# A change to a kernel

A Trainium2 kernel in raw Bass. Each change is traced through the code before it is run; then its result is given, and at the end why.

## The inputs

From the reference program:

~~~python
D_MODEL = 1024
BATCH = 1
SEQ = 1024
DEPTH = 2
DEC_BATCH = 8
DEC_SEQ = 1
PAST_LEN = 4096
PAGE_SIZE = 128
N_AB = (DEPTH + 1) // 2
N_C = DEPTH // 2
SB_HEADS = 8
SB_HEAD_DIM = 64
SB_WIDTH = SB_HEADS * SB_HEAD_DIM
SB_BLOCK = 128
SB_LOGIT_BIAS_INIT = -8.0
GDN_HEADS = 4
GDN_DK = 128
GDN_DV = 128
GDN_WIDTH = GDN_HEADS * GDN_DV
GDN_CONV_DIM = GDN_HEADS * (2 * GDN_DK + GDN_DV)
CONV_W = 4
GDN_CHUNK = 64
AB_SIZES = (SB_WIDTH, SB_WIDTH, SB_WIDTH, SB_WIDTH, GDN_CONV_DIM, GDN_WIDTH, GDN_HEADS, GDN_HEADS)
AB_IN = 4 * SB_WIDTH + GDN_CONV_DIM + GDN_WIDTH + 2 * GDN_HEADS
AB_OUT = SB_WIDTH + GDN_WIDTH
RET_HEADS = 4
RET_DK = D_MODEL // RET_HEADS
RET_DV = 2 * D_MODEL // RET_HEADS
RET_WIDTH = RET_HEADS * RET_DV
RET_CHUNK = 128
ROPE_BASE = 10000.0
C_SIZES = (RET_HEADS * RET_DK, RET_HEADS * RET_DK, RET_WIDTH, RET_WIDTH)
C_IN = 2 * RET_HEADS * RET_DK + 2 * RET_WIDTH
MEM_LEN = 256
XA_HEADS = 4
XA_HEAD_DIM = D_MODEL // XA_HEADS
NORM_EPS = 1e-6
~~~

The reference program's inputs, by name, type and shape:

~~~text
x_prompt: float32 [1, 1024, 1024]
x_sample: float32 [8, 1, 1024]
mem_prompt: float32 [1, 256, 1024]
cache_sb_k: float32 [1, 320, 128, 8, 64]
cache_sb_v: float32 [1, 320, 128, 8, 64]
state_gdn: float32 [1, 8, 4, 128, 128]
state_gdn_conv: float32 [1, 8, 3, 1536]
state_ret: float32 [1, 8, 4, 256, 512]
cache_mem_k: float32 [2, 8, 256, 4, 256]
cache_mem_v: float32 [2, 8, 256, 4, 256]
page_table: int32 [8, 32]
norm_mix_g: float32 [2, 1024]
norm_xa_g: float32 [2, 1024]
w_in_ab: float32 [1, 1024, 4104]
sb_logit_bias: float32 [1, 8]
conv_w_gdn: float32 [1, 4, 1536]
gdn_a_log: float32 [1, 4]
gdn_dt_bias: float32 [1, 4]
gdn_norm_g: float32 [1, 128]
w_out_ab: float32 [1, 1024, 1024]
w_in_c: float32 [1, 1024, 6144]
ret_norm_g: float32 [1, 512]
w_out_c: float32 [1, 2048, 1024]
xa_wq: float32 [2, 1024, 1024]
xa_wk: float32 [2, 1024, 1024]
xa_wv: float32 [2, 1024, 1024]
xa_wo: float32 [2, 1024, 1024]
norm_final_g: float32 [1024]
~~~

## The kernel

This version passes the check below. Parts that the changes do not touch are left out, as marked.

~~~python
import concourse.bass as bass
import numpy as np
from concourse import mybir
from contextlib import ExitStack
D = 1024
T = 1024
S = 8
NT = T + S
MEM = 256
PAST_PAGES = 32
PAGE = 128
N_PHYS = 320
# ... lines 13 to 16 left out
KT = D // 128
NCH = 3
CH = NT // NCH
# ... lines 20 to 24 left out
AB_Q, AB_K, AB_GATES, AB_V, AB_QKV = 0, 4, 8, 9, 13
AB_Z = 25
# ... lines 27 to 65 left out
    pos = np.concatenate([np.arange(T), np.full(S, PAST_PAGES * PAGE)]).astype(np.float32)
# ... lines 67 to 84 left out
    def semaphore(self, name):
        s = self.nc.alloc_semaphore(name)
        self.used = (*self.used, s)
        return s
    def recycle(self, most=100):
        if len(self.used) > most:
            self.nc.all_engine_barrier()
            self.nc.clear_and_free_semaphores(list(self.used))
            self.nc.all_engine_barrier()
            self.used = ()
# ... lines 95 to 109 left out
def dram_tile(ap, t):
    return ap[bass.ds(t, 1)].rearrange("o p n -> (o p) n")
def inverse_root_mean(act, k, r, sum_banks, sum_done, log_done, r_done):
    act.wait_ge(sum_done, 1)
    act.activation(r[:, :].rearrange("p (c n) -> p c n", c=NCH), sum_banks, k.AF.Ln, bias=k.c("eps"),
                   scale=1.0 / D).then_inc(log_done, 1)
    act.wait_ge(log_done, 1)
    act.activation(r[:, :], r[:, :], k.AF.Exp, scale=-0.5).then_inc(r_done, 1)
def linear(k, w, w0, n_tiles, hi, lo, load=None, norm=None, fresh=None, funcs=(), out=None, resid=None, sumsq=False,
           beside=None):
    k.recycle()
    nc, ALU, AF, f32, f32r, ps = k.nc, k.ALU, k.AF, k.f32, k.f32r, k.ps
    SLOTS = 4
    SUM_BANK = 3
    with ExitStack() as ctx:
        def sb(name, shape, dt=f32):
            return ctx.enter_context(nc.sbuf_tensor(k.name(name), shape, dt))
        def one(name):
            return k.semaphore(k.name(name))
        def sem(name, n=2):
            return [one(f"{name}{u}") for u in range(n)]
        raw = sb("w_raw", [128, 2, KT * 128])
        w_hi = sb("w_hi", [128, 2, KT * 128], f32r)
        w_lo = sb("w_lo", [128, 2, KT * 128], f32r)
        stage = sb("stage", [128, 2, NT]) if resid is None else None
        loaded, hi_done, lo_done = sem("w_loaded"), sem("w_hi_done"), sem("w_lo_done")
        mm_done, evac_done, stored = sem("mm_done"), sem("evac_done"), sem("stored")
        n_y = SLOTS if load else 2
        y = sb("in_raw", [128, n_y, NT])
        y_in = sem("y_in", SLOTS)
        y_done, x_hi_done, x_lo_done = one("y_done"), one("x_hi_done"), one("x_lo_done")
        if norm:
            rstd = sb("rstd", [128, NT])
            sum_done, log_done, r_done = one("sum_done"), one("log_done"), one("rstd_done")
        if sumsq or fresh:
            sq = sb("sq", [128, 2, NT])
            sq_done, add_done = sem("sq_done"), one("add_done")
# ... lines 147 to 154 left out
        block = ctx.enter_context(nc.Block())
        @block.sync
        def _(sp):
            def store(i, u):
                sp.wait_ge(evac_done[u], i + 1)
                sp.dma_start(dram_tile(out, 2 * i + u), stage[:, u, :]).then_inc(stored[u], 16)
# ... lines 161 to 212 left out
            def scaled(kt):
                if kt >= 2:
                    dve.wait_ge(x_lo_done, kt - 1)
                g = norm[0][:, norm[1] + kt:norm[1] + kt + 1]
                dve.scalar_tensor_tensor(y[:, kt % 2, :], k.x[:, kt, :], g, rstd[:, :], ALU.mult,
                                         ALU.mult).then_inc(y_done, 1)
# ... lines 219 to 233 left out
            def _(pool):
                beside(pool, stored)
        if resid is None:
            @block.vector
            def _(dve):
                def body(i, first, us):
                    for u in us:
                        split_hi(dve, dve.tensor_copy, i, u, first)
                        split_lo(dve, i, u)
                seq(dve, n_tiles, body, lambda: input_low(dve))
            @block.scalar
            def _(act):
                def evacuate(i, u, first, func):
                    act.wait_ge(mm_done[u], i + 1)
                    if not first:
                        act.wait_ge(stored[u], 16 * i)
                    act.activation(stage[:, u, :].rearrange("p (c n) -> p c n", c=NCH), acc(u),
                                   func).then_inc(evac_done[u], 1)
# ... lines 252 to 270 left out
                def square(i, u):
                    act.wait_ge(evac_done[u], i + 1)
                    t = 2 * i + u
                    act.activation(sq[:, u, :], resid[:, bass.ds(t, 1), :].rearrange("p o n -> p (o n)"),
                                   AF.Square).then_inc(sq_done[u], 1)
# ... lines 276 to 288 left out
            def _(pool):
                def body(i, first, us):
                    for u in us:
                        split_lo(pool, i, u)
                seq(pool, n_tiles, body)
# ... lines 294 to 311 left out
            def product(u, kt, c):
                o, a, b = ps[:, 3 * u + c, 0:CH], kt * 128, kt * 128 + 128
                h, l = hi[:, kt, c * CH:c * CH + CH], lo[:, kt, c * CH:c * CH + CH]
                pe.matmul(o, w_hi[:, u, a:b], h, start=(kt == 0), stop=False)
                pe.matmul(o, w_hi[:, u, a:b], l, start=False, stop=False)
                return pe.matmul(o, w_lo[:, u, a:b], h, start=False, stop=(kt == KT - 1))
# ... lines 318 to 346 left out
def final_norm(k, g, g_col, out):
    k.recycle()
    nc, ALU, f32, ps = k.nc, k.ALU, k.f32, k.ps
    SLOTS = 4
    with ExitStack() as ctx:
        def sb(name, shape):
            return ctx.enter_context(nc.sbuf_tensor(k.name(name), shape, f32))
        rstd = sb("rstd", [128, NT])
        y = sb("y", [128, SLOTS, NT])
        sum_done, log_done, r_done, y_done = (k.semaphore(k.name(n)) for n in ("sum_done", "log_done", "r_done", "y_done"))
        stored = [k.semaphore(k.name(f"stored{u}")) for u in range(SLOTS)]
        block = ctx.enter_context(nc.Block())
        @block.scalar
        def _(act):
            act.preload_act_table_set("natural_log_exp_and_others")
            inverse_root_mean(act, k, rstd, ps[:, 0:NCH, 0:CH], sum_done, log_done, r_done)
        @block.tensor
        def _(pe):
            for c in range(NCH):
                last = pe.matmul(ps[:, c, 0:CH], k.c("ones"), k.sumsq[:, c * CH:c * CH + CH], start=True, stop=True)
            last.then_inc(sum_done, 1)
        @block.vector
        def _(dve):
            dve.wait_ge(r_done, 1)
            for kt in range(KT):
                if kt >= SLOTS:
                    dve.wait_ge(stored[kt % SLOTS], 16 * (kt // SLOTS))
                dve.scalar_tensor_tensor(y[:, kt % SLOTS, :], k.x[:, kt, :], g[:, g_col + kt:g_col + kt + 1], rstd[:, :],
                                         ALU.mult, ALU.mult).then_inc(y_done, 1)
        @block.sync
        def _(sp):
            for kt in range(KT):
                sp.wait_ge(y_done, kt + 1)
# ... lines 380 to 412 stand in the diff
    nc, ALU, AF, f32, f32r, ps = k.nc, k.ALU, k.AF, k.f32, k.f32r, k.ps
# ... lines 414 to 418 left out
    NZ = 6
    ZB, OB = 0, NZ
# ... lines 421 to 424 left out
        _, c, i = SB_STEPS[t % NS]
# ... lines 426 to 428 left out
    with ExitStack() as ctx:
        def sb(name, shape, dt=f32):
            return ctx.enter_context(nc.sbuf_tensor(k.name(name), shape, dt))
        def sem(name):
            return k.semaphore(k.name(name))
        raw = sb("kq_raw", [128, 2, 2, T])
# ... lines 435 to 451 left out
        z_done, zc_done, e_done, l_done, sp_done, hi_done, lo_done = (
            sem(x) for x in ("z", "zc", "e", "l", "sp", "sp_hi", "sp_lo"))
        acc_done, sum_done, a_done, av_done, og_done, stored, zeroed, copied = (
            sem(x) for x in ("acc", "sum", "a", "av", "og", "stored", "zeroed", "copied"))
        block = ctx.enter_context(nc.Block())
# ... lines 457 to 468 left out
            def store(p):
                sp.dma_start(dram_tile(og, p)[:, 0:T], gated[:, :]).then_inc(stored, 16)
# ... lines 471 to 596 left out
            def low(p, t):
                n0 = n0_of(t)
                dve.wait_ge(hi_done, NS * p + t + 1)
                dve.tensor_tensor(sp_lo[:, t % 3, n0:512], sp_[:, t % 3, n0:512], sp_hi[:, t % 3, n0:512].bitcast(f32),
                                  ALU.subtract).then_inc(lo_done, 1)
# ... lines 602 to 658 left out
            def high(p, t, first):
                n0 = n0_of(t)
                act.wait_ge(sp_done, NS * p + t + 1)
                if t >= 3 or not first:
                    act.wait_ge(sum_done, NS * p + t - 2)
                act.copy(sp_hi[:, t % 3, n0:512], sp_[:, t % 3, n0:512]).then_inc(hi_done, 1)
# ... lines 665 to 701 left out
        def _(pool):
            pool.memset(zeros[:, :], 0.0).then_inc(zeroed, 1)
            pool.wait_ge(zeroed, 1)
            def body(p, first, last):
                for s in range(NS):
# ... lines 707 to 714 left out
                    if n0 < n1:
                        last_op = pool.tensor_tensor(acc_new[:, n0:n0 + 128], sp_new[:, n0:n0 + 128], zeros[:, :], ALU.add)
                    if not top[s]:
                        pool.wait_ge(acc_done, NA * p + accs(s))
# ... lines 719 to 728 stand in the diff
    NJ = NP // G
# ... lines 730 to 745 stand in the diff
        qbc = sb("q_rows", [128, S, 512])
        kp, vp = sb("k_pages", [128, 2, G * 512]), sb("v_pages", [128, 2, G * 512])
        prod = sb("prod", [128, G * 512])
        z, zc, sp_ = sb("z", [128, W]), sb("zc", [128, W]), sb("softplus", [128, W])
        suf = sb("suffix", [128, 2, W])
        a = sb("a", [128, W])
        om = sb("masked", [128, 512])
# ... lines 753 to 776 stand in the diff
        def pages(eng, cache, dst, sem_, s, j):
            for g in range(G):
                page = eng.value_load(pt[0:1, bass.ds(s * NP + j * G + g, 1)], min_val=0, max_val=N_PHYS - 1)
                eng.dma_start(dst[:, j % 2, g * 512:(g + 1) * 512], dram_tile(cache, page)).then_inc(sem_[j % 2], 16)
        @block.gpsimd
        def _(pool):
            pool.wait_ge(setup, 48)
            def step(s, first):
                for j in range(NJ):
                    if not (first and j < 2):
                        pool.wait_ge(pv_done, NJ * s + j - 1)
                    pages(pool, cache_v, vp, v_in, s, j)
            loop(pool, S, step)
        @block.sync
        def _(sp):
            sp.dma_start(pt[:, :], page_table).then_inc(setup, 16)
            sp.dma_start(bias_all[:, :], bias.broadcast_to((128, SBH))).then_inc(setup, 16)
            sp.dma_start(qs[:, :, :], ab[AB_Q:AB_Q + 4, :, T:NT].rearrange("t p n -> p t n")).then_inc(setup, 16)
# ... lines 795 to 822 stand in the diff
            sp.wait_ge(os_done, S)
            sp.wait_ge(stored[2], 16 * S)
            sp.dma_start(gate[:, :, :], ab[AB_Z:AB_Z + 4, :, T:NT].rearrange("t p n -> p t n")).then_inc(gate_in, 16)
            sp.wait_ge(gated_done, 1)
            sp.dma_start(og[0:4, :, T:NT].rearrange("t p n -> p t n"), gated[:, :, :]).then_inc(og_stored, 16)
            sp.wait_ge(og_stored, 16)
        @block.vector
        def _(dve):
            v3 = lambda x: x.rearrange("p (n h) -> p n h", h=SBH)
            v4 = lambda x: x.rearrange("p (g n) -> p g n", g=G)
            def split(s, first, pos):
                _, _, slot = W_ORDER[pos]
                dve.wait_ge(loaded[pos], 16 * (s + 1))
                v = at(s, first, pos, back(SLOT, pos))
                if v is not None:
# ... lines 838 to 846 stand in the diff
                if not (first and j == 0):
                    dve.wait_ge(red_done, NJ * s + j)
                dve.tensor_tensor(v4(prod[:, :]), v4(kp[:, j % 2, :]),
                                  qbc[:, bass.ds(s, 1), :].broadcast_to((128, G, 512)), ALU.mult).then_inc(prod_done, 1)
# ... lines 851 to 855 left out
            def sums(s, first):
# ... lines 857 to 869 left out
                src = sp_[:, :]
                for n in range(5):
                    sh = SBH << n
                    dst = suf[:, n % 2, :]
# ... lines 874 to 877 left out
                    src = dst
            def exponent(s):
                dve.wait_ge(sum_done, s + 1)
                dve.tensor_tensor(zc[:, :], z[:, :], ps[:, SUMB, 0:W], ALU.add).then_inc(t_done, 1)
            def mask(s, first):
                dve.wait_ge(pv_done, NJ * s + NJ)
                if not first:
# ... lines 885 to 896 stand in the diff
            dve.wait_ge(setup, 48)
# ... lines 898 to 902 left out
            sums(0, True)
# ... lines 904 to 911 stand in the diff
                    sums(s + 1, False)
# ... lines 913 to 920 left out
        def _(act):
# ... lines 922 to 924 left out
            def softplus(s):
# ... lines 926 to 928 left out
                act.activation(zc[:, :], zc[:, :], AF.Ln, bias=k.c("ones")[:, 0:1]).then_inc(l_done, 1)
            def weights(s, first):
                act.wait_ge(t_done, s + 1)
                if not first:
                    act.wait_ge(pv_done, NJ * s)
# ... lines 934 to 940 stand in the diff
                act.wait_ge(mm_done, NPOS * s + pos + 1)
# ... lines 942 to 961 stand in the diff
                    act.wait_ge(early_stored[n % 3], 16 * (n // 3))
                act.copy(stage[:, n % 3, :].rearrange("p (c n) -> p c n", c=NCH),
                         ps[:, 3 * (n % 2):3 * (n % 2) + 3, 0:CH]).then_inc(early_evac, 1)
                act.wait_ge(early_evac, n + 1)
                act.dma_start(ab[early0 + n], stage[:, n % 3, :]).then_inc(early_stored[n % 3], 16)
            softplus(0)
            weights(0, True)
            def step(s, first, last=False):
                for pos in range(NPOS):
                    evacuate(s, first, pos)
                if not last:
                    softplus(s + 1)
                    weights(s + 1, False)
                column(s)
            loop(act, S - 1, step)
# ... lines 977 to 984 stand in the diff
            for s in range(S):
# ... lines 986 to 999 left out
            def product(slot, bank, mov, chunks, width):
                for c in range(chunks):
                    o = ps[:, bank + c, 0:width]
                    for kt in range(KT):
                        x, y = kt * 128, kt * 128 + 128
                        h, l = mov[0][:, kt, c * width:c * width + width], mov[1][:, kt, c * width:c * width + width]
                        pe.matmul(o, w_hi[:, slot, x:y], h, start=(kt == 0), stop=False)
                        pe.matmul(o, w_hi[:, slot, x:y], l, start=False, stop=False)
# ... lines 1008 to 1025 stand in the diff
                    if not first:
                        pe.wait_ge(om_done, s)
                pe.wait_ge(v_in[j % 2], 64 * (NJ // 2 * s + j // 2 + 1))
                for g in range(G):
                    last = pe.matmul(ps[32 * g:32 * g + 32, OB, :], a[:, j * 32:j * 32 + 32],
                                     vp[:, j % 2, g * 512:(g + 1) * 512], start=(j == 0), stop=(j == NJ - 1))
                last.then_inc(pv_done, 1)
# ... lines 1033 to 1039 stand in the diff
            for n in range(NE):
                pe.wait_ge(early_lo, n + 1)
                if n >= 2:
                    pe.wait_ge(early_evac, n - 1)
                product(n % 3, 3 * (n % 2), (hi, lo), NCH, CH).then_inc(early_mm, 1)
            pe.wait_ge(early_evac, NE)
# ... lines 1046 to 1053 stand in the diff
                if not first:
                    pe.wait_ge(os_done, s)
# ... lines 1056 to 1058 left out
def gdn_front(k, ab, conv, conv_w, conv_buf, conv_s):
    k.recycle()
    nc, ALU, AF, f32, ps = k.nc, k.ALU, k.AF, k.f32, k.ps
    N, NQK, TAPS, GROUP = 3 * GH, 2 * GH, 4, 2
    OUTS = 4
    HALVES = T // 512
    with ExitStack() as ctx:
        def sb(name, shape):
            return ctx.enter_context(nc.sbuf_tensor(k.name(name), shape, f32))
        def sem(name):
            return k.semaphore(k.name(name))
# ... lines 1070 to 1075 left out
        y = sb("silu", [128, N, NT])
        tail = sb("conv_tail", [128, N, S, TAPS - 1])
        r, out = sb("l2_r", [128, 2, NT]), sb("l2_out", [128, OUTS, NT])
        x_in = [sem(f"x_in{g}") for g in range(N // GROUP)]
        small_in, zeroed, diag_done, chain, conv_done, pe_conv_done, chain_s, tail_done = (
            sem(n) for n in ("small_in", "zeroed", "diag", "chain", "conv", "pe_conv", "chain_s", "tail"))
        silu_done, silu_v_done, silu_s_done, sq_done, ss_done, log_done, r_done, y_done, v_stored, tail_stored = (
            sem(n) for n in ("silu", "silu_v", "silu_s", "sq", "ss", "log", "r", "y", "v_st", "tail_st"))
        stored = [sem(f"st{u}") for u in range(OUTS)]
        block = ctx.enter_context(nc.Block())
# ... lines 1086 to 1206 left out
def gdn(k, ab, conv, og, gains, a_log, dt_bias, state_in, state_p, state_s):
    nc, ALU, AF, f32, ps = k.nc, k.ALU, k.AF, k.f32, k.ps
    NG = NCK * GH
    NP = 2 * GH
    with ExitStack() as ctx:
        def sb(name, shape):
            return ctx.enter_context(nc.sbuf_tensor(k.name(name), shape, f32))
# ... lines 1214 to 1217 left out
        with nc.sbuf_tensor(k.name("gc_rows"), [128, NG, 128], f32) as gc_rows:
# ... lines 1219 to 1222 left out
def gdn_gates(k, ab, a_log, dt_bias, beta, cols, gs, gc_rows):
    k.recycle()
    nc, ALU, AF, f32, ps = k.nc, k.ALU, k.AF, k.f32, k.ps
    NG, NTT = NCK * GH, NCK + 1
    with ExitStack() as ctx:
        def sb(name, shape):
            return ctx.enter_context(nc.sbuf_tensor(k.name(name), shape, f32))
        def sem(name):
            return k.semaphore(k.name(name))
        raw = sb("gates_raw", [8, NT])
# ... lines 1233 to 1241 left out
            sem(n) for n in ("loaded", "zeroed", "transposed", "gt", "x", "clip", "e", "u", "ru", "rest", "rest2",
                             "ln", "log1p", "sp", "al", "g", "sums", "row", "row_copied", "c0", "c1", "c2", "c3",
                             "c1b", "beta", "eg", "sel", "sel_sum", "gs"))
        block = ctx.enter_context(nc.Block())
# ... lines 1246 to 1248 left out
        def _(sp):
            sp.dma_start(raw[:, :], ab[AB_GATES][0:8, :]).then_inc(loaded, 16)
            sp.dma_start(al[:, :], a_log.broadcast_to((128, GH))).then_inc(loaded, 16)
            sp.dma_start(db[:, :], dt_bias.broadcast_to((128, GH))).then_inc(loaded, 16)
        @block.gpsimd
        def _(pool):
            pool.memset(gt[:, NCK, :], 0.0).then_inc(zeroed, 1)
# ... lines 1256 to 1339 left out
    nc, ALU, AF, f32, ps = k.nc, k.ALU, k.AF, k.f32, k.ps
# ... lines 1341 to 1343 left out
        def sb(name, shape):
            return ctx.enter_context(nc.sbuf_tensor(k.name(name), shape, f32))
        def sem(name):
            return k.semaphore(k.name(name))
# ... lines 1348 to 1353 left out
        loaded, col_done, diff_done, clip_done, exp_done, dec_done = (
            sem(n) for n in ("loaded", "col", "diff", "clip", "exp", "dec"))
# ... lines 1356 to 1359 left out
            sem(n) for n in ("kt", "vt", "kbed", "kd", "vbd", "w", "u", "wc", "uc", "er", "qe"))
# ... lines 1361 to 1366 left out
        def bank(b, j):
            return ps[:, 2 * b + j // 4, j % 4 * 128:j % 4 * 128 + 128]
# ... lines 1369 to 1383 left out
        block = ctx.enter_context(nc.Block())
# ... lines 1385 to 1529 left out
    nc, ALU, AF, f32, ps = k.nc, k.ALU, k.AF, k.f32, k.ps
    assert NCK == 2 * GH
    with ExitStack() as ctx:
        def sb(name, shape):
            return ctx.enter_context(nc.sbuf_tensor(k.name(name), shape, f32))
        def sem(name):
            return k.semaphore(k.name(name))
# ... lines 1537 to 1540 left out
        sq, r, y, out = (sb(n, [128, 2, GH, 128]) for n in ("gn_sq", "gn_r", "gn_y", "gn_out"))
        st = sb("sample_states", [128, GH, S, 128])
# ... lines 1543 to 1546 left out
        sq_done, ss_done, log_done, r_done, y_done, out_done = (sem(n) for n in ("sq", "ss", "log", "r", "y", "out"))
# ... lines 1548 to 1558 left out
        block = ctx.enter_context(nc.Block())
# ... lines 1560 to 1726 left out
    nc, ALU, AF, f32, ps = k.nc, k.ALU, k.AF, k.f32, k.ps
# ... lines 1728 to 1740 left out
        def sb(name, shape):
            return ctx.enter_context(nc.sbuf_tensor(k.name(name), shape, f32))
        def sem(name):
            return k.semaphore(k.name(name))
# ... lines 1745 to 1751 left out
        head_in, stored = ([sem(f"{n}{u}") for u in range(2)] for n in ("head_in", "stored"))
# ... lines 1753 to 1761 left out
        om = sb("xs_masked", [2 * NR, HALF])
# ... lines 1763 to 1768 left out
        block = ctx.enter_context(nc.Block())
# ... lines 1770 to 1786 left out
            def store(n):
                sp.wait_ge(oc_done, n + 1)
                sp.dma_start(og[2 * (n // PER):2 * (n // PER) + 2, :, BT * (n % PER):BT * (n % PER) + BT]
                             .rearrange("t p n -> p t n"), o[:, n % 2]).then_inc(stored[n % 2], 16)
# ... lines 1791 to 1922 left out
            def weights(n):
                dve.wait_ge(e_done, NB * (n + 1))
                dve.reciprocal(rs[:, n % 2, :], sm[:, n % 2, :]).then_inc(rs_done, 1)
                dve.wait_ge(rs_done, n + 1)
                dve.tensor_tensor(p[:, n % 2], p[:, n % 2], rs[:, n % 2, :, None].broadcast_to((128, NB, MEM)),
                                  ALU.mult).then_inc(p_done, 1)
# ... lines 1929 to 2012 left out
    def sb(name):
        return ctx.enter_context(k.nc.sbuf_tensor(k.name(name), [128, 2, NT], k.f32))
    return sb("rope"), sb("rot_x"), sb("rot_t"), sb("ret_q"), sb("ret_k")
def rotate(k, pool, cc, h, cs, x, t, q, kk, before=None):
    ALU = k.ALU
    x_in, parts, done = (k.semaphore(k.name(n)) for n in ("rot_in", "rot_products", "rotated"))
    n = 0
    for j, (t0, dst) in enumerate(((C_Q, q), (C_K, kk))):
# ... lines 2021 to 2052 left out
    nc, ALU, AF, f32, ps = k.nc, k.ALU, k.AF, k.f32, k.ps
# ... lines 2054 to 2058 left out
        def sb(name, shape):
            return ctx.enter_context(nc.sbuf_tensor(k.name(name), shape, f32))
        def sem(name):
            return k.semaphore(k.name(name))
# ... lines 2063 to 2070 left out
        sq, y, out = (sb(n, [128, 2, DV, 128]) for n in ("ret_sq", "ret_y", "ret_out"))
# ... lines 2072 to 2081 left out
        sq_done, ss_done, log_done, r_done, y_done, out_done = (sem(n) for n in ("sq", "ss", "log", "r", "y", "out"))
        ks_done, rows_done, scaled, new_done, so_done = (sem(n) for n in ("ks", "rows", "scaled", "new", "so"))
# ... lines 2084 to 2090 left out
        block = ctx.enter_context(nc.Block())
# ... lines 2092 to 2314 left out
            def _(pool):
                pool.wait_ge(o_done, 1)
                rotate(k, pool, cc, h + 1, *rotation)
# ... lines 2318 to 2327 left out
G_MIX, G_XA, G_FINAL, G_GDN, G_RET, G_W = 0, 16, 32, 40, 41, 45
def trunk_program(nc, ins, outs, upto=99):
# ... lines 2330 to 2334 left out
    def name(x):
        count[0] += 1
        return f"{x}_{count[0]}"
    k.name = name
    with ExitStack() as ctx:
        def scratch(n, shape):
            return nc.dram_tensor(n, shape, f32, kind="Internal").ap()
        ab = scratch("ab", (AB_TILES, 128, NT))
        cc = scratch("cc", (C_TILES, 128, NT))
        og = scratch("og", (16, 128, NT))
        xq = scratch("xq", (KT, 128, NT))
        conv = scratch("conv", (12, 128, NT))
        k.ps = ctx.enter_context(nc.psum_tensor("ps", [128, 8, 512], f32))
        consts = ctx.enter_context(nc.sbuf_tensor("consts_sb", [128, CONST_W], f32))
        sb_mask = ctx.enter_context(nc.sbuf_tensor("sb_mask_sb", [128, 128], f32))
        gains = ctx.enter_context(nc.sbuf_tensor("gains_sb", [128, G_W], f32))
        k.sb_mask = sb_mask
        k.c = lambda n: consts[:, CONST[n][0]:CONST[n][1]]
        def halves(tokens):
            hi = nc.sbuf_tensor(name("in_hi"), [128, KT, tokens], k.f32r)
# ... lines 2355 to 2370 stand in the diff
            return
        sb_prompt(k, ab, og, ins["sb_bias"], [
            (x[:, :, :], ins["x_t"].rearrange("t p n -> p t n")),
            (outs["sb_k_t"], ab[AB_K:AB_K + 4]), (outs["sb_v_t"], ab[AB_V:AB_V + 4]),
# ... lines 2375 to 2381 left out
        def project_out(w, w0, tile0, sumsq=True):
# ... lines 2383 to 2396 left out
        with ExitStack() as stack:
            tiles = rotary_tiles(k, stack)
            a, b = halves(NT)
            with a as hi, b as lo:
                linear(k, ins["w_c"], 0, C_TILES, hi, lo, norm=(gains, G_MIX + KT),
                       funcs=((C_PLAIN, AF.Copy), (C_TILES - C_PLAIN, AF.Silu)), out=cc,
# ... lines 2403 to 2427 left out
    ins = {n: nc.dram_tensor(f"in_{n}", arrays[n].shape, mybir.dt.from_np(arrays[n].dtype), kind="ExternalInput").ap()
           for n in INPUTS}
    outs = {n: nc.dram_tensor(f"out_{n}", shape, mybir.dt.float32, kind="ExternalOutput").ap()
            for n, shape in OUTPUTS.items()}
# ... lines 2432 to 2442 left out
    a["x_t"] = to_tiles(np.concatenate([i["x_prompt"][0], i["x_sample"][:, 0]], axis=0))
    a["mem_t"] = to_tiles(i["mem_prompt"][0])
# ... lines 2445 to 2449 left out
    a["w_ab"] = weight_tiles(np.concatenate([q, kk, gates, v, qkv, z, gz], axis=1))
# ... lines 2451 to 2455 left out
    a["w_mem"] = np.concatenate([weight_tiles(x) for l in range(2) for x in (i["xa_wk"][l], i["xa_wv"][l])], axis=0)
# ... lines 2457 to 2475 left out
    mem = [from_tiles(got["mem_kv_t"][8 * j:8 * j + 8]) for j in range(4)]
# ... lines 2477 to 2486 left out
~~~

## The check

Each version is built for the chip and then run in the instruction-level simulator with its race detector on. The run must end, and the outputs must be finite and agree with the reference within bounds. A version can fail by a data race, a semaphore race, a deadlock, NaN or inf, wrong values, a read of memory that it has not written, or a refusal by the build. The simulator fills memory that was never written with NaN and refuses most reads of bytes that still belong to an earlier tile.

## Change 1, to the kernel above

~~~diff
--- before.py
+++ after.py
@@ -380,33 +380,6 @@
                 sp.dma_start(out[kt], y[:, kt % SLOTS, :]).then_inc(stored[kt % SLOTS], 16)
             for u in range(SLOTS):
                 sp.wait_ge(stored[u], 16 * (KT // SLOTS))
-def load_split(k, src, src0, hi, lo, tokens):
-    k.recycle()
-    nc, ALU, f32 = k.nc, k.ALU, k.f32
-    SLOTS = 4
-    with ExitStack() as ctx:
-        y = ctx.enter_context(nc.sbuf_tensor(k.name("in_raw"), [128, SLOTS, tokens], f32))
-        loaded = [k.semaphore(k.name(f"loaded{u}")) for u in range(SLOTS)]
-        hi_done = k.semaphore(k.name("hi_done"))
-        lo_done = k.semaphore(k.name("lo_done"))
-        block = ctx.enter_context(nc.Block())
-        @block.sync
-        def _(sp):
-            for kt in range(KT):
-                if kt >= SLOTS:
-                    sp.wait_ge(lo_done, kt - SLOTS + 1)
-                sp.dma_start(y[:, kt % SLOTS, :], src[src0 + kt]).then_inc(loaded[kt % SLOTS], 16)
-        @block.scalar
-        def _(act):
-            for kt in range(KT):
-                act.wait_ge(loaded[kt % SLOTS], 16 * (kt // SLOTS + 1))
-                act.copy(hi[:, kt, :], y[:, kt % SLOTS, :]).then_inc(hi_done, 1)
-        @block.vector
-        def _(dve):
-            for kt in range(KT):
-                dve.wait_ge(hi_done, kt + 1)
-                dve.tensor_tensor(lo[:, kt, :], y[:, kt % SLOTS, :], hi[:, kt, :].bitcast(f32),
-                                  ALU.subtract).then_inc(lo_done, 1)
 SB_STEPS = [(u, c, i) for u in range(2) for c in range(2) for i in range(4 * c + 3, -1, -1)]
 def sb_prompt(k, ab, og, bias, copies):
     k.recycle()
@@ -719,10 +692,181 @@
                         last_op = pool.tensor_tensor(acc_new[:, n1:512], acc_old[:, n1:512], sp_new[:, n1:512], ALU.add)
                     last_op.then_inc(acc_done, 1)
             pairs(pool, body)
-W_PLAIN, W_SILU, W_MEM = 2, 1, 4
-W_ORDER = (("plain", 0, 0), ("mem", 0, 1), ("plain", 1, 2), ("mem", 1, 0), ("silu", 0, 1), ("mem", 2, 2),
-           ("mem", 3, 1))
-def weave(k, early0, w_ab, hi, lo, ab, w_mem, m_hi, m_lo, mem_kv, og, cache_k, cache_v, page_table, bias):
+HEAD_MEM, HEAD_Q = 32, 4
+HEAD_ORDER = tuple(("mem", n) for n in range(24)) + tuple(("q", n) for n in range(HEAD_Q)) + tuple(
+    ("mem", n) for n in range(24, HEAD_MEM))
+def head(k, x_t, mem_t, tables, w_ab, w_mem, gains, g_col, hi, lo, ab, mem_kv):
+    k.recycle()
+    nc, ALU, AF, f32, f32r, ps = k.nc, k.ALU, k.AF, k.f32, k.f32r, k.ps
+    N = len(HEAD_ORDER)
+    RAW, W, ST = 3, 3, 2
+    SUMS_AT, NORM_AT = 12, 14
+    SUM_BANK, M_BANK = 3, 6
+    first_q = HEAD_ORDER.index(("q", 0))
+    with ExitStack() as ctx:
+        def sb(name, shape, dt=f32):
+            return ctx.enter_context(nc.sbuf_tensor(k.name(name), shape, dt))
+        def sem(name):
+            return k.semaphore(k.name(name))
+        x = sb("layer0_in", [128, KT, NT])
+        mem, m_hi, m_lo = sb("mem_raw", [128, KT, MEM]), sb("mem_hi", [128, KT, MEM], f32r), sb("mem_lo", [128, KT, MEM], f32r)
+        raw = sb("hd_raw", [128, RAW, KT * 128])
+        w_hi, w_lo = sb("hd_hi", [128, W, KT * 128], f32r), sb("hd_lo", [128, W, KT * 128], f32r)
+        m_stage, stage = sb("hd_mem_stage", [128, ST, MEM]), sb("hd_stage", [128, ST, NT])
+        sq, sumsq, rstd, y = sb("sq", [128, 2, NT]), sb("sumsq", [128, NT]), sb("rstd", [128, NT]), sb("in_raw", [128, 2, NT])
+        mem_in, tables_in, mem_hi_done, mem_lo_done = (sem(n) for n in ("mem_in", "tables_in", "mem_hi", "mem_lo"))
+        x_in = [sem(f"x_in{kt}") for kt in range(KT)]
+        loaded = [sem(f"hd_loaded{u}") for u in range(RAW)]
+        hi_done, lo_done, mm_done, evac_done = sem("hd_hi"), sem("hd_lo"), sem("hd_mm"), sem("hd_evac")
+        m_stored = [sem(f"hd_mst{u}") for u in range(ST)]
+        q_stored = [sem(f"hd_qst{u}") for u in range(ST)]
+        sq_done, add_done, sum_done, log_done, r_done, y_done, x_hi_done, x_lo_done = (
+            sem(n) for n in ("sq", "add", "sum", "log", "rstd", "y", "x_hi", "x_lo"))
+        block = ctx.enter_context(nc.Block())
+        def bank(n):
+            kind, t = HEAD_ORDER[n]
+            return ps[:, M_BANK + t % 2, 0:MEM] if kind == "mem" else ps[:, 3 * (t % 2):3 * (t % 2) + NCH, 0:CH]
+        def same_bank(n):
+            kind, t = HEAD_ORDER[n]
+            return HEAD_ORDER.index((kind, t - 2)) if t >= 2 else None
+        @block.sync
+        def _(sp):
+            def weights(n):
+                kind, t = HEAD_ORDER[n]
+                if n >= RAW:
+                    sp.wait_ge(lo_done, n - RAW + 1)
+                sp.dma_start(raw[:, n % RAW, :], w_mem[t] if kind == "mem" else w_ab[AB_Q + t]).then_inc(loaded[n % RAW], 16)
+            def store(n):
+                kind, t = HEAD_ORDER[n]
+                sp.wait_ge(evac_done, n + 1)
+                if kind == "mem":
+                    sp.dma_start(mem_kv[t], m_stage[:, t % ST, :]).then_inc(m_stored[t % ST], 16)
+                else:
+                    sp.dma_start(ab[AB_Q + t], stage[:, t % ST, :]).then_inc(q_stored[t % ST], 16)
+            sp.dma_start(mem[:, :, :], mem_t.rearrange("t p n -> p t n")).then_inc(mem_in, 16)
+            for n in range(RAW):
+                weights(n)
+            for kt in range(KT):
+                sp.dma_start(x[:, kt, :], x_t[kt]).then_inc(x_in[kt], 16)
+                if kt == 0:
+                    for dst, src in tables:
+                        sp.dma_start(dst, src).then_inc(tables_in, 16)
+            for n in range(N):
+                if n + RAW < N:
+                    weights(n + RAW)
+                if n >= 1:
+                    store(n - 1)
+            store(N - 1)
+            for u in range(ST):
+                sp.wait_ge(m_stored[u], 16 * (HEAD_MEM // ST))
+                sp.wait_ge(q_stored[u], 16 * (HEAD_Q // ST))
+        @block.scalar
+        def _(act):
+            def high(n):
+                act.wait_ge(loaded[n % RAW], 16 * (n // RAW + 1))
+                if n >= W:
+                    act.wait_ge(mm_done, n - W + 1)
+                act.copy(w_hi[:, n % W, :], raw[:, n % RAW, :]).then_inc(hi_done, 1)
+            def square(kt):
+                act.wait_ge(x_in[kt], 16)
+                if kt >= 2:
+                    act.wait_ge(add_done, kt)
+                act.activation(sq[:, kt % 2, :], x[:, kt, :], AF.Square).then_inc(sq_done, 1)
+            def evacuate(n):
+                kind, t = HEAD_ORDER[n]
+                act.wait_ge(mm_done, n + 1)
+                if t >= ST:
+                    act.wait_ge((m_stored if kind == "mem" else q_stored)[t % ST], 16 * (t // ST))
+                if kind == "mem":
+                    act.copy(m_stage[:, t % ST, :], bank(n)).then_inc(evac_done, 1)
+                else:
+                    act.copy(stage[:, t % ST, :].rearrange("p (c n) -> p c n", c=NCH), bank(n)).then_inc(evac_done, 1)
+            act.preload_act_table_set("natural_log_exp_and_others")
+            act.wait_ge(mem_in, 16)
+            act.copy(m_hi[:, :, :], mem[:, :, :]).then_inc(mem_hi_done, 1)
+            high(0)
+            high(1)
+            for n in range(N):
+                if n + 2 < N:
+                    high(n + 2)
+                if 2 <= n < 2 + KT:
+                    square(n - 2)
+                if n == NORM_AT - 1:
+                    inverse_root_mean(act, k, rstd, ps[:, SUM_BANK:SUM_BANK + NCH, 0:CH], sum_done, log_done, r_done)
+                if NORM_AT <= n < NORM_AT + KT:
+                    kt = n - NORM_AT
+                    act.wait_ge(y_done, kt + 1)
+                    act.copy(hi[:, kt, :], y[:, kt % 2, :]).then_inc(x_hi_done, 1)
+                evacuate(n)
+        @block.vector
+        def _(dve):
+            def low(n):
+                dve.wait_ge(hi_done, n + 1)
+                dve.tensor_tensor(w_lo[:, n % W, :], raw[:, n % RAW, :], w_hi[:, n % W, :].bitcast(f32),
+                                  ALU.subtract).then_inc(lo_done, 1)
+            def scaled(kt):
+                if kt >= 2:
+                    dve.wait_ge(x_lo_done, kt - 1)
+                dve.scalar_tensor_tensor(y[:, kt % 2, :], x[:, kt, :], gains[:, g_col + kt:g_col + kt + 1], rstd[:, :],
+                                         ALU.mult, ALU.mult).then_inc(y_done, 1)
+            def low_input(kt):
+                dve.wait_ge(x_hi_done, kt + 1)
+                dve.tensor_tensor(lo[:, kt, :], y[:, kt % 2, :], hi[:, kt, :].bitcast(f32),
+                                  ALU.subtract).then_inc(x_lo_done, 1)
+            dve.wait_ge(mem_hi_done, 1)
+            dve.tensor_tensor(m_lo[:, :, :], mem[:, :, :], m_hi[:, :, :].bitcast(f32), ALU.subtract).then_inc(mem_lo_done, 1)
+            low(0)
+            low(1)
+            dve.memset(sumsq[:, :], 0.0).then_inc(add_done, 1)
+            for n in range(N):
+                if n + 2 < N:
+                    low(n + 2)
+                if 3 <= n < 3 + KT:
+                    kt = n - 3
+                    dve.wait_ge(sq_done, kt + 1)
+                    dve.wait_ge(add_done, kt + 1)
+                    dve.tensor_tensor(sumsq[:, :], sumsq[:, :], sq[:, kt % 2, :], ALU.add).then_inc(add_done, 1)
+                if n == NORM_AT - 1:
+                    dve.wait_ge(tables_in, 16 * len(tables))
+                    dve.wait_ge(r_done, 1)
+                    scaled(0)
+                if NORM_AT <= n < NORM_AT + KT:
+                    kt = n - NORM_AT
+                    if kt + 1 < KT:
+                        scaled(kt + 1)
+                    low_input(kt)
+        @block.tensor
+        def _(pe):
+            pe.wait_ge(mem_lo_done, 1)
+            for n in range(N):
+                kind, t = HEAD_ORDER[n]
+                pe.wait_ge(lo_done, n + 1)
+                if same_bank(n) is not None:
+                    pe.wait_ge(evac_done, same_bank(n) + 1)
+                if n == first_q:
+                    pe.wait_ge(x_lo_done, KT)
+                    pe.wait_ge(r_done, 1)
+                mov, chunks, width = ((m_hi, m_lo), 1, MEM) if kind == "mem" else ((hi, lo), NCH, CH)
+                for c in range(chunks):
+                    o = bank(n) if kind == "mem" else ps[:, 3 * (t % 2) + c, 0:CH]
+                    for kt in range(KT):
+                        a, b = kt * 128, kt * 128 + 128
+                        h, l = mov[0][:, kt, c * width:c * width + width], mov[1][:, kt, c * width:c * width + width]
+                        pe.matmul(o, w_hi[:, n % W, a:b], h, start=(kt == 0), stop=False)
+                        pe.matmul(o, w_hi[:, n % W, a:b], l, start=False, stop=False)
+                        last = pe.matmul(o, w_lo[:, n % W, a:b], h, start=False, stop=(kt == KT - 1))
+                last.then_inc(mm_done, 1)
+                if n == SUMS_AT:
+                    pe.wait_ge(tables_in, 16 * len(tables))
+                    pe.wait_ge(add_done, KT + 1)
+                    for c in range(NCH):
+                        last = pe.matmul(ps[:, SUM_BANK + c, 0:CH], k.c("ones"), sumsq[:, c * CH:c * CH + CH], start=True,
+                                         stop=True)
+                    last.then_inc(sum_done, 1)
+W_PLAIN, W_SILU = 2, 1
+W_ORDER = (("plain", 0, 0), ("plain", 1, 1), ("silu", 0, 2))
+W_AT = (0, 3, 6)
+def weave(k, early0, w_ab, hi, lo, ab, og, cache_k, cache_v, page_table, bias):
     k.recycle(0)
     nc, ALU, AF, f32, f32r, ps = k.nc, k.ALU, k.AF, k.f32, k.f32r, k.ps
     NP, G = PAST_PAGES, 4
@@ -730,16 +874,17 @@
     W = NP * SBH
     SUF = 10
     NPOS = len(W_ORDER)
-    A_BANK, M_BANK, SUMB, OB, CB = 0, 3, 5, 6, 7
+    BANK = (0, 3, 0)
+    SUMB, OB, CB = 6, 7, 6
+    COL = W
     with ExitStack() as ctx:
         def sb(name, shape, dt=f32):
             return ctx.enter_context(nc.sbuf_tensor(k.name(name), shape, dt))
         def sem(name):
             return k.semaphore(k.name(name))
-        raw = sb("wv_raw", [128, 2, KT * 128])
+        raw = sb("wv_raw", [128, 3, KT * 128])
         w_hi, w_lo = sb("wv_hi", [128, 3, KT * 128], f32r), sb("wv_lo", [128, 3, KT * 128], f32r)
         stage = sb("wv_stage", [128, 3, NT])
-        m_stage = sb("wv_mem_stage", [128, 2, MEM])
         pt = sb("page_table", [1, S * NP], mybir.dt.int32)
         qs, gate = sb("qs", [128, 4, S]), sb("gate", [128, 4, S])
         bias_all = sb("bias_all", [128, SBH])
@@ -753,24 +898,22 @@
         osT, gated = sb("osT", [128, 4, S]), sb("gated", [128, 4, S])
         loaded = [sem(f"w_loaded{n}") for n in range(NPOS)]
         hi_done, lo_done, mm_done, evac_done = sem("w_hi"), sem("w_lo"), sem("mm"), sem("evac")
-        stored = [sem(f"w_stored{n}") for n in range(5)]
+        stored = [sem(f"w_stored{n}") for n in range(3)]
         (setup, q_rows, q_copied, prod_done, red_done, zb_done, zc_done, e_done, l_done, sp_done, suf_done,
          sum_done, t_done, a_done, pv_done, om_done, col_done, os_done, gate_in, gated_done, og_stored) = (
             sem(x) for x in ("setup", "q_rows", "q_copied", "prod", "red", "zb", "zc", "e", "l", "sp", "suf", "sum",
                              "t", "a", "pv", "om", "col", "os", "gate_in", "gated", "og_stored"))
         NE = AB_V - early0
-        early_in = [sem(f"early_in{n}") for n in range(2)]
+        early_in = [sem(f"early_in{n}") for n in range(3)]
         early_stored = [sem(f"early_st{n}") for n in range(3)]
         early_hi, early_lo, early_mm, early_evac = sem("early_hi"), sem("early_lo"), sem("early_mm"), sem("early_evac")
         k_in, v_in = [sem("k_in0"), sem("k_in1")], [sem("v_in0"), sem("v_in1")]
         block = ctx.enter_context(nc.Block())
-        RAW = [pos % 2 for pos in range(NPOS)]
         SLOT = [x[2] for x in W_ORDER]
-        BANK = [M_BANK + n % 2 if kind == "mem" else A_BANK for kind, n, _ in W_ORDER]
         def back(of, pos):
             return next(d for d in range(1, NPOS + 1) if of[(pos - d) % NPOS] == of[pos])
         def store_slot(kind, n):
-            return {"plain": n, "silu": 2, "mem": 3 + n % 2}[kind]
+            return {"plain": n, "silu": 2}[kind]
         def at(step, first, pos, d):
             v = NPOS * step + pos + 1 - d
             return v if not first or v > 0 else None
@@ -795,28 +938,28 @@
             sp.wait_ge(setup, 48)
             def weights(s, first, pos):
                 kind, n, _ = W_ORDER[pos]
-                v = at(s, first, pos, back(RAW, pos))
+                v = at(s, first, pos, back(SLOT, pos))
                 if v is not None:
                     sp.wait_ge(lo_done, v)
                 else:
                     sp.wait_ge(early_lo, NE)
-                t = {"plain": AB_V + W_PLAIN * s + n, "silu": AB_Z + s, "mem": W_MEM * s + n}[kind]
-                sp.dma_start(raw[:, RAW[pos], :], dram_tile(w_mem if kind == "mem" else w_ab, t)).then_inc(loaded[pos], 16)
+                t = {"plain": AB_V + W_PLAIN * s + n, "silu": AB_Z + s}[kind]
+                sp.dma_start(raw[:, SLOT[pos], :], dram_tile(w_ab, t)).then_inc(loaded[pos], 16)
             def k_pages(s, j, first):
                 if not (first and j < 2):
                     sp.wait_ge(prod_done, NJ * s + j - 1)
                 pages(sp, cache_k, kp, k_in, s, j)
             def step(s, first, last=False):
                 for j in range(NJ):
-                    if j < NPOS:
-                        weights(s, first, j)
+                    if j in W_AT:
+                        weights(s, first, W_AT.index(j))
                     if not last:
                         k_pages(s + 1, j, False)
             for j in range(NJ):
                 if j < NE:
-                    if j >= 2:
-                        sp.wait_ge(early_lo, j - 1)
-                    sp.dma_start(raw[:, j % 2, :], w_ab[early0 + j]).then_inc(early_in[j % 2], 16)
+                    if j >= 3:
+                        sp.wait_ge(early_lo, j - 2)
+                    sp.dma_start(raw[:, j % 3, :], w_ab[early0 + j]).then_inc(early_in[j % 3], 16)
                 k_pages(0, j, True)
             loop(sp, S - 1, step)
             step(S - 1, False, last=True)
@@ -838,9 +981,9 @@
                     dve.wait_ge(mm_done, v)
                 else:
                     dve.wait_ge(early_mm, NE)
-                dve.tensor_copy(w_hi[:, slot, :], raw[:, RAW[pos], :]).then_inc(hi_done, 1)
+                dve.tensor_copy(w_hi[:, slot, :], raw[:, slot, :]).then_inc(hi_done, 1)
                 dve.wait_ge(hi_done, NPOS * s + pos + 1)
-                dve.tensor_tensor(w_lo[:, slot, :], raw[:, RAW[pos], :], w_hi[:, slot, :].bitcast(f32),
+                dve.tensor_tensor(w_lo[:, slot, :], raw[:, slot, :], w_hi[:, slot, :].bitcast(f32),
                                   ALU.subtract).then_inc(lo_done, 1)
             def scores(s, j, first):
                 dve.wait_ge(k_in[j % 2], 64 * (NJ // 2 * s + j // 2 + 1))
@@ -885,12 +1028,12 @@
                     dve.wait_ge(col_done, s)
                 dve.tensor_tensor(om[:, :], ps[:, OB, :], k.c("sb_diag"), ALU.mult).then_inc(om_done, 1)
             def early_split(n):
-                dve.wait_ge(early_in[n % 2], 16 * (n // 2 + 1))
+                dve.wait_ge(early_in[n % 3], 16 * (n // 3 + 1))
                 if n >= 3:
                     dve.wait_ge(early_mm, n - 2)
-                dve.tensor_copy(w_hi[:, n % 3, :], raw[:, n % 2, :]).then_inc(early_hi, 1)
+                dve.tensor_copy(w_hi[:, n % 3, :], raw[:, n % 3, :]).then_inc(early_hi, 1)
                 dve.wait_ge(early_hi, n + 1)
-                dve.tensor_tensor(w_lo[:, n % 3, :], raw[:, n % 2, :], w_hi[:, n % 3, :].bitcast(f32),
+                dve.tensor_tensor(w_lo[:, n % 3, :], raw[:, n % 3, :], w_hi[:, n % 3, :].bitcast(f32),
                                   ALU.subtract).then_inc(early_lo, 1)
             early_split(0)
             early_split(1)
@@ -904,8 +1047,8 @@
             exponent(0)
             def step(s, first, last=False):
                 for j in range(NJ):
-                    if j < NPOS:
-                        split(s, first, j)
+                    if j in W_AT:
+                        split(s, first, W_AT.index(j))
                     if not last:
                         scores(s + 1, j, False)
                 if not last:
@@ -934,7 +1077,7 @@
                 act.activation(a[:, :], zc[:, :], AF.Exp).then_inc(a_done, 1)
             def column(s):
                 act.wait_ge(col_done, s + 1)
-                act.copy(osT[:, :, bass.ds(s, 1)], ps[:, CB, 0:4].rearrange("p (f o) -> p f o", o=1)).then_inc(os_done, 1)
+                act.copy(osT[:, :, bass.ds(s, 1)], ps[:, CB, COL:COL + 4].rearrange("p (f o) -> p f o", o=1)).then_inc(os_done, 1)
             def evacuate(s, first, pos):
                 kind, n, _ = W_ORDER[pos]
                 st = store_slot(kind, n)
@@ -942,20 +1085,13 @@
                 if first and pos == 0:
                     for e in range(3):
                         act.wait_ge(early_stored[e], 16 * len(range(e, NE, 3)))
-                if kind == "mem":
-                    if not first or n >= 2:
-                        act.wait_ge(stored[st], 16 * (2 * s + n // 2))
-                    act.copy(m_stage[:, n % 2, :], ps[:, M_BANK + n % 2, 0:MEM]).then_inc(evac_done, 1)
-                    act.wait_ge(evac_done, NPOS * s + pos + 1)
-                    act.dma_start(dram_tile(mem_kv, W_MEM * s + n), m_stage[:, n % 2, :]).then_inc(stored[st], 16)
-                else:
-                    if not first:
-                        act.wait_ge(stored[st], 16 * s)
-                    act.activation(stage[:, st, :].rearrange("p (c n) -> p c n", c=NCH), ps[:, A_BANK:A_BANK + 3, 0:CH],
-                                   AF.Silu if kind == "silu" else AF.Copy).then_inc(evac_done, 1)
-                    act.wait_ge(evac_done, NPOS * s + pos + 1)
-                    t = AB_Z + s if kind == "silu" else AB_V + W_PLAIN * s + n
-                    act.dma_start(dram_tile(ab, t), stage[:, st, :]).then_inc(stored[st], 16)
+                if not first:
+                    act.wait_ge(stored[st], 16 * s)
+                act.activation(stage[:, st, :].rearrange("p (c n) -> p c n", c=NCH), ps[:, BANK[pos]:BANK[pos] + 3, 0:CH],
+                               AF.Silu if kind == "silu" else AF.Copy).then_inc(evac_done, 1)
+                act.wait_ge(evac_done, NPOS * s + pos + 1)
+                t = AB_Z + s if kind == "silu" else AB_V + W_PLAIN * s + n
+                act.dma_start(dram_tile(ab, t), stage[:, st, :]).then_inc(stored[st], 16)
             for n in range(NE):
                 act.wait_ge(early_mm, n + 1)
                 if n >= 3:
@@ -977,8 +1113,6 @@
             step(S - 1, False, last=True)
             for n in range(3):
                 act.wait_ge(stored[n], 16 * S)
-            for n in range(3, 5):
-                act.wait_ge(stored[n], 32 * S)
         @block.tensor
         def _(pe):
             pe.wait_ge(setup, 48)
@@ -1008,18 +1142,14 @@
                         last = pe.matmul(o, w_lo[:, slot, x:y], h, start=False, stop=(kt == KT - 1))
                 return last
             def tile(s, first, pos):
-                kind, _, slot = W_ORDER[pos]
+                _, _, slot = W_ORDER[pos]
                 pe.wait_ge(lo_done, NPOS * s + pos + 1)
                 v = at(s, first, pos, back(BANK, pos))
                 if v is not None:
                     pe.wait_ge(evac_done, v)
                 else:
                     pe.wait_ge(early_evac, NE)
-                if kind == "mem":
-                    mov, chunks, width = (m_hi, m_lo), 1, MEM
-                else:
-                    mov, chunks, width = (hi, lo), NCH, CH
-                product(slot, BANK[pos], mov, chunks, width).then_inc(mm_done, 1)
+                product(slot, BANK[pos], (hi, lo), NCH, CH).then_inc(mm_done, 1)
             def values(s, j, first):
                 if j == 0:
                     pe.wait_ge(a_done, s + 1)
@@ -1033,7 +1163,7 @@
             def columns(s, first):
                 pe.wait_ge(om_done, s + 1)
                 for f in range(4):
-                    last = pe.matmul(ps[:, CB, f:f + 1], om[:, f * 128:f * 128 + 128], k.c("ones")[:, 0:1],
+                    last = pe.matmul(ps[:, CB, COL + f:COL + f + 1], om[:, f * 128:f * 128 + 128], k.c("ones")[:, 0:1],
                                      start=True, stop=True)
                 last.then_inc(col_done, 1)
             pe.wait_ge(q_copied, S)
@@ -1046,8 +1176,8 @@
             sums(0, True)
             def step(s, first, last=False):
                 for j in range(NJ):
-                    if j < NPOS:
-                        tile(s, first, j)
+                    if j in W_AT:
+                        tile(s, first, W_AT.index(j))
                     values(s, j, first)
                 if not last:
                     sums(s + 1, False)
@@ -2355,16 +2485,12 @@
             lo = nc.sbuf_tensor(name("in_lo"), [128, KT, tokens], k.f32r)
             return hi, lo
         AF = k.AF
-        (a, b), (c, d) = halves(NT), halves(MEM)
-        with a as hi, b as lo, c as m_hi, d as m_lo:
-            with nc.sbuf_tensor("layer0_in", [128, KT, NT], f32) as x, nc.sbuf_tensor("layer0_sumsq", [128, NT], f32) as sumsq:
-                k.x, k.sumsq = x, sumsq
-                linear(k, ins["w_ab"], 0, AB_K, hi, lo, norm=(gains, G_MIX), fresh=(ins["x_t"], (
-                    (gains[:, :], ins["gains"]), (consts[:, :], ins["consts"]), (sb_mask[:, :], ins["sb_mask"]))),
-                    funcs=((AB_K, AF.Copy),), out=ab)
-            load_split(k, ins["mem_t"], 0, m_hi, m_lo, MEM)
-            weave(k, AB_K, ins["w_ab"], hi, lo, ab, ins["w_mem"], m_hi, m_lo, outs["mem_kv_t"], og, ins["cache_k"],
-                  ins["cache_v"], ins["page_table"], ins["sb_bias"])
+        a, b = halves(NT)
+        with a as hi, b as lo:
+            head(k, ins["x_t"], ins["mem_t"], ((gains[:, :], ins["gains"]), (consts[:, :], ins["consts"]),
+                                               (sb_mask[:, :], ins["sb_mask"])),
+                 ins["w_ab"], ins["w_mem"], gains, G_MIX, hi, lo, ab, outs["mem_kv_t"])
+            weave(k, AB_K, ins["w_ab"], hi, lo, ab, og, ins["cache_k"], ins["cache_v"], ins["page_table"], ins["sb_bias"])
         x = ctx.enter_context(nc.sbuf_tensor("residual", [128, KT, NT], f32))
         k.x, k.sumsq = x, ctx.enter_context(nc.sbuf_tensor("sumsq", [128, NT], f32))
         if upto < 2:
~~~

### Trace

1. Diff, in order.
- `load_split` goes.
- `head` arrives: x, mem, 3 raw slots, 3 `w_hi`/`w_lo` slots, memory banks 6 and 7, q banks 0-2 and 3-5, norm sums in 3-5, 31 semaphores.
- `weave` loses the memory tiles. `W_ORDER` has 3 entries, `W_AT = (0, 3, 6)`, raw has 3 slots, `BANK = (0, 3, 0)`, `SUMB, OB, CB = 6, 7, 6`, `COL = 256`, and `stored` has 3.
- SP weights, DVE splits, ACT evacuation, PE tiles and columns follow that.
- `trunk_program` calls `head`, then `weave`.

2. Does `head` fit? Bytes per partition: x 33024, mem trio 24576, raw 12288, `w_hi`+`w_lo` 24576, stages 2048+8256, sq 8256, sumsq 4128, rstd 4128, y 8256, making 129536. With hi and lo (66048) it is 195584.
The old `weave`, counting only printed tiles: hi/lo and memory halves 82432, raw 8192, weights 24576, stages 14432, pt 1024, small ones 288, qbc 16384, pages 32768, prod 8192, z/zc/sp 3072, suf 2048, a 1024, om 2048, making 196480. The same consts, mask and gains lie beside both. The passing total was larger, and the new `weave` shrinks by 14336. Space holds.

3. Weight ring in `head`. SP `weights(3)` waits `lo_done` 1, so raw slot 0 has been read by both `high(0)` and `low(0)`. `high(3)` waits `mm_done` 1, which covers product 0's reads of slot 0; `low(3)` follows `hi_done` 4. Middle, n=14: load after `lo_done` 12, high after `mm_done` 12. Last, n=35: load after `lo_done` 33, high after `mm_done` 33. Each `loaded[u]` gets its next DMA only after the previous count was consumed, so 16*(n//3+1) names one transfer.

4. Can the three engines block one another? ACT iteration n begins with `high(n+2)`, needing `mm_done` n, that is product n-1. That product needs `low(n-1)`, at DVE iteration n-3, and the evacuation of n-3. All lie earlier.
Squares: at ACT n=4, `square(2)` waits `add_done` 2. The memset gives 1 and add(0), at DVE iteration 3, gives 2; that iteration first needs `hi_done` 6 from ACT iteration 3. At n=9, `square(7)` waits 7, add(5) at DVE iteration 8. No loop appears.

5. The norm. After product 12, PE waits `tables_in` 48 and `add_done` 9; add(7) is at DVE iteration 10. ACT at n=13 issues `high(15)` (needs `mm_done` 13) before waiting `sum_done`, so DVE's `low(15)` is not starved. `k.c("eps")` and `ones` are loaded by then: `sum_done` follows the `tables_in` wait. DVE then waits `r_done` and makes `scaled(0)`.
At n=14, ACT copies y slot 0 after `y_done` 1; DVE makes `scaled(1)`, then `low_input(0)` after `x_hi_done` 1. At n=15, `scaled(2)` waits `x_lo_done` 1, covering both readers of slot 0. The last, `low_input(7)`, is at n=21; PE waits `x_lo_done` 8 at n=24, so hi and lo are complete.

6. PSUM in `head`. Memory tiles alternate banks 6 and 7; tile t waits evacuation of t-2, including n=28 (t=24), whose partner is index 22. q1 writes banks 3-5 where the sums stood; PE's `pe.wait_ge(r_done, 1)` at the first q closes this. q2 waits q0's evacuation. Accumulation groups never share an open bank.

7. Stages. Evacuation t waits `16 * (t // ST)` on its stage's semaphore. SP issues `store(n-1)` after `weights(n+3)`, which needs only `lo_done` n+1. Store n-2, the latest that evacuation n can need, is issued in SP iteration n-1, after `lo_done` n. Final waits are 256 and 32: 16 and 2 stores per slot.

8. Early tiles in `weave`: NE = 9-4 = 5. Loads j=3 and 4 wait `early_lo` 1 and 2 before reusing raw 0 and 1; DVE waits `early_in[n%3]` at 16, 16, 16, 32, 32. Step 0's weights find `v` = -2, -1, 0, hence None, and wait `early_lo` 5.

9. Steady state. `back(SLOT, pos)` is 3, so at s=3, pos 1, SP waits `lo_done` 8, the third-step value, and DVE waits `mm_done` 8. Both name the previous user of slot 1. At s=7 pos 2 both are 21.
For banks, `back` gives 1, 3, 2: pos 0 waits evac 3s, pos 1 waits 3s-1, pos 2 waits 3s+1. In step 0 the first two fall to `early_evac` and pos 2 waits 1. All correct.
SP interleaves weights at j=0,3,6 with the pages; DVE splits at the same j before `scores`, so neither holds the other.

10. Stores: slots 0, 1, 2 take one tile per step, waited at 16*s; the first evacuation clears the early stores. Plain tiles run 9..24, silu 25..32. `mem_kv` writes and their waits left together.

11. The sharpest change: sums occupy bank 6 columns 0-255 and `columns` writes 256-259 of that bank. The PSUM page warns that two engines on one bank and quadrant collide even at disjoint columns.
 (a) PE `sums(s+1)` against ACT `column(s-1)`: PE's tile at pos 2 waited evac 3s+1, which ACT issues after `column(s-1)`; ACT is FIFO. Ordered.
 (b) ACT `column(s)` against DVE `exponent(s+1)`: ACT's `weights(s+1)` waits `t_done` s+2 first. Ordered.
 (c) PE `sums(s+1)` against `exponent(s)`: `values` waited `a_done` s+1, which follows `t_done`. Ordered.
 (d) PE `columns(s)` against DVE `exponent(s+1)`: `columns` waits only `om_done` s+1, from `mask(s)`. If `exponent(s+1)` stands before `mask(s)` on DVE, that wait covers it; if after, nothing orders the two and the bank collides. Those DVE calls are in the omitted lines 913-920. The neighbouring engines put the next step's softmax first (`weights` before `column`, `sums` before `columns`), but that does not decide DVE's order.

12. Bits: `columns` with start=True clears bank 6's bits, not data; the sums group is already stopped. So the sums' values survive.

13. Removed names: `A_BANK`, `W_MEM` and `load_split` have no printed remaining use, and `M_BANK` only in `head`, which sets its own; omitted lines cannot be checked. `k.x` and `k.sumsq` are set after `weave`, and `head` uses its own.

14. Everything printed closes. The open risk is 11(d), a PSUM bank race, which hinges on unseen order. The riskiest access is `columns` into bank 6, closed by `pe.wait_ge(om_done, s + 1)` if the exponent precedes the mask. The forecast is a pass, with a race as the main alternative.

Verdict before the run: it passes the check (chance of passing: 67 in 100).

### Result

The version passed the check. It also gave the right result on a Trainium2 chip.

## Why change 1 passed

A near version failed with a data race:

~~~text
RaceCondition: Single-core race (core 0)
WRITE(sq_12) without proper synchronization with prior op READ(sq_12) which is DVE instruction #9, but this WRITE is only synchronized with DVE instructions through #6.
Prior Instruction I-484 : DVE TensorTensor wait:S[add_40]>=1 out=[dt.float32@sumsq_13_set:[[1032, 128], [1, 1032]]] in=[dt.float32@sumsq_13_set:[[1032, 128], [1, 1032]], dt.float32@sq_12_set:[[2064, 128], [1, 1032]]] op=AluOpType.add  update:S[add_40]++1
[cut]
~~~

From that version to this one:

~~~diff
--- before.py
+++ after.py
@@ -771,5 +771,5 @@
                 act.wait_ge(x_in[kt], 16)
                 if kt >= 2:
-                    act.wait_ge(add_done, kt - 1)
+                    act.wait_ge(add_done, kt)
                 act.activation(sq[:, kt % 2, :], x[:, kt, :], AF.Square).then_inc(sq_done, 1)
             def evacuate(n):
~~~

The rule comes from the code: a two-slot buffer that one compute engine reads and another compute engine rewrites may be rewritten only after its last reader is known complete, here by its own count. `dve.memset(sumsq[:, :], 0.0).then_inc(add_done, 1)` leaves `add_done` at 1, so add(j) raises it to j+2. `square(kt)` overwrites the slot that add(kt-2) reads, and that add brings the count to exactly kt. Hence `act.wait_ge(add_done, kt)` covers the reader.

The near version's `kt - 1` forgets the memset's count. `square(2)` then waits for 1, which the memset alone meets, while add(0) may still be reading slot 0.

The message fits. Counting VectorE from 1: m_lo, low(0), low(1), memset, low(2), low(3), low(4), low(5), add(0) makes add(0) #9. The write was ordered only through #6, low(3): ahead of `square(2)`, `high(6)` waits `mm_done` 4, product 3, which waits `lo_done` 4. The weight ring therefore cannot supply the missing order. The message names I-484 as the reader; that the writer is `square(2)` is likely, since the part naming it is cut. A chip run of the near version: not run.

Bank 6, shared by sums and columns, is ordered by the waits step 11 lists, except one case that rests on unprinted lines.

The trace in hindsight. Step 4 came nearest: "The memset gives 1 and add(0), at DVE iteration 3, gives 2" is the count that protects `sq`. It was used only to exclude a deadlock; no step asks whether the overwrite of `sq` follows its reader.

Step 2's "small ones 288" is false: it counts qs, gate and bias_all, but `osT` and `gated`, also printed, add 256, giving 544 and a total of 196736. The conclusion stands.

Steps 11(d) and 13 rested on left-out lines. The pass shows no race was found between `columns` and `exponent` and no missing name broke the build. Step 14 ranked bank 6 riskiest; the near version broke at `sq`.

To carry over. When a new ring's free-slot wait uses a counter that an initial memset also increments, recompute for the first reused slot which instruction brings the count to the awaited value, and check that it is that slot's last reader or is ordered after it.
